# A change to a kernel

A Trainium2 kernel in Tile. Each change is traced through the code before it is run; then its result is given, and at the end why.

## The inputs

From the reference program:

~~~python
D_MODEL = 1024
BATCH = 1
SEQ = 1024
DEPTH = 1
CONV_CH = D_MODEL
CONV_WIDTH = 31
N_HEADS = 16
HEAD_DIM = 64
ATTN_DIM = N_HEADS * HEAD_DIM
DILATION_GROUPS = ((128, 1), (512, 4), (2048, 16))
ATTN_BLOCK = 128
D_FF = 2816
FFN_CONV_WIDTH = 3
EPS = 1e-6
SPLITS = (2 * CONV_CH, 2 * CONV_CH + ATTN_DIM, 2 * CONV_CH + 2 * ATTN_DIM, 2 * CONV_CH + 3 * ATTN_DIM)
IN_COLS = 2 * CONV_CH + 3 * ATTN_DIM + 2 * D_MODEL
kernel_name = "hybrid_conformer_conv_dilated_attn_block"
_drawn_inputs = setup_inputs
def setup_inputs(seed: int = 0) -> dict:
    key = jax.random.key(seed)
    ks = jax.random.split(key, 18)
    f32 = jnp.float32
    def nrm(k, shape, scale):
        return jax.random.normal(k, shape, f32) * scale
    return {
        'x': nrm(ks[0], (BATCH, SEQ, D_MODEL), 1.0),
        'norm1_g': 1.0 + nrm(ks[1], (DEPTH, D_MODEL), 0.1),
        'w_in': nrm(ks[2], (DEPTH, D_MODEL, IN_COLS), D_MODEL ** -0.5),
        'gate_b': nrm(ks[3], (DEPTH, 2 * D_MODEL), 0.02),
        'conv_w': nrm(ks[4], (DEPTH, CONV_WIDTH, CONV_CH), CONV_WIDTH ** -0.5),
        'conv_b': nrm(ks[5], (DEPTH, CONV_CH), 0.02),
        'conv_norm_g': 1.0 + nrm(ks[6], (DEPTH, CONV_CH), 0.1),
        'w_conv_out': nrm(ks[7], (DEPTH, CONV_CH, D_MODEL), CONV_CH ** -0.5),
        'q_norm_g': 1.0 + nrm(ks[8], (DEPTH, HEAD_DIM), 0.1),
        'k_norm_g': 1.0 + nrm(ks[9], (DEPTH, HEAD_DIM), 0.1),
        'w_attn_out': nrm(ks[10], (DEPTH, ATTN_DIM, D_MODEL), ATTN_DIM ** -0.5),
        'w_out': nrm(ks[11], (DEPTH, D_MODEL, D_MODEL), D_MODEL ** -0.5),
        'norm2_g': 1.0 + nrm(ks[12], (DEPTH, D_MODEL), 0.1),
        'w_up': nrm(ks[13], (DEPTH, D_MODEL, 2 * D_FF), D_MODEL ** -0.5),
        'ffn_conv_w': nrm(ks[14], (DEPTH, FFN_CONV_WIDTH, 2 * D_FF), FFN_CONV_WIDTH ** -0.5),
        'ffn_conv_b': nrm(ks[15], (DEPTH, 2 * D_FF), 0.02),
        'w_down': nrm(ks[16], (DEPTH, D_FF, D_MODEL), D_FF ** -0.5),
    }
def setup_inputs(seed=0):
    import zlib
    import numpy as np
    out = dict(_drawn_inputs(seed))
    spreads = {}
    factors = {'gate_b': 8.0, 'conv_b': 4.126, 'q_norm_g': 4.121, 'k_norm_g': 3.58, 'ffn_conv_b': 4.043}
    for name, (base, spread) in spreads.items():
        noise = np.random.default_rng([zlib.crc32(name.encode()), seed]).standard_normal(out[name].shape)
        drawn = base * np.exp(spread * noise) if base else spread * noise
        out[name] = __import__('jax').numpy.asarray(drawn.astype(out[name].dtype))
    for name, factor in factors.items():
        out[name] = (out[name] * factor).astype(out[name].dtype)
    return out
~~~

## The kernel

This version passes the check below. Parts that the changes do not touch are left out, as marked.

~~~python
from collections import deque
from contextlib import ExitStack
import numpy as np
import concourse.bass as bass
import concourse.bacc as bacc
import concourse.tile as tile
from concourse import mybir
from concourse.bass_utils import run_bass_kernel_spmd
from concourse.masks import make_identity
from concourse._compat import with_exitstack
F32 = mybir.dt.float32
F32R = mybir.dt.float32r
AF = mybir.ActivationFunctionType
ALU = mybir.AluOpType
AX = mybir.AxisListType
PSUM = bass.MemoryType.PSUM
DRAM = bass.MemoryType.DRAM
P = 128
D = 1024
T = 1024
KT = D // P
H = 16
DH = 64
DFF = 2816
FT = DFF // P
CW = 31
FW = 3
EPS = 1e-6
LAG = 3
FILL = (1.35, 3.05, 1.6, 1.7, 1.45, 2.7, 1.9, 2.0)
BACK = 5
SHARE = 0.6
COVER = (24, 8, 20)
BY_POOL = (3, 6)
EARLY = 2
WARM = 14
C_CW = 0
C_CB = C_CW + KT * CW
C_CG = C_CB + KT
C_GB = C_CG + KT
C_FW = C_GB + 2 * KT
C_FB = C_FW + 2 * FT * FW
C_QG = C_FB + 2 * FT
C_KG = C_QG + 1
C_N = C_KG + 1
@with_exitstack
def block_kernel(ctx: ExitStack, tc: tile.TileContext, x, xT, w_first, g1, g2, pack, mask,
                 w_ch, w_qkv, w_co, w_ao, w_o, w_up, w_down, out):
    nc = tc.nc
    act, dve, pool, pe, sp = nc.scalar, nc.vector, nc.gpsimd, nc.tensor, nc.sync
    cst = ctx.enter_context(tc.tile_pool(name="cst", bufs=1))
    wp = ctx.enter_context(tc.tile_pool(name="wp", bufs=1))
    psB = ctx.enter_context(tc.tile_pool(name="psB", bufs=4, space=PSUM))
    psA_cm = tc.tile_pool(name="psA", bufs=2, space=PSUM, reuse_waits="tile")
    psA = psA_cm.__enter__()
    dr = ctx.enter_context(tc.tile_pool(name="dr", bufs=1, space=DRAM))
    def big_ps(name):
        return psA.tile([P, T], F32, tag="A", name=name)
    def bank_ps(name):
        return psB.tile([P, 512], F32, tag="B", name=name)
    pk = cst.tile([P, C_N], F32, name="pk")
    ident = cst.tile([P, P], F32, name="ident")
    ones = cst.tile([P, P], F32, name="ones")
    mhalf = cst.tile([P, 8], F32, name="mhalf")
    qkg = cst.tile([P, 1], F32, name="qkg")
    def split(hi, lo, src, by=dve):
        act.activation(hi, src, AF.Copy)
        by.tensor_tensor(out=lo, in0=src, in1=hi.bitcast(F32), op=ALU.subtract)
    def stage(src, name):
        raw = wp.tile([P, 1024], F32, tag="raw", bufs=4, name=f"raw_{name}")
        sp.dma_start(raw.rearrange("p (a b) -> p a b", a=src.shape[1]) if len(src.shape) == 3 else raw, src)
        return raw
    def wsplit(src, name, by=dve):
        hi = wp.tile([P, 1024], F32R, tag="whi", bufs=4, name=f"hi_{name}")[:, : src.shape[1]]
        lo = wp.tile([P, 1024], F32R, tag="wlo", bufs=4, name=f"lo_{name}")[:, : src.shape[1]]
        split(hi, lo, src, by)
        return hi, lo
    def wpiece(src, name, raw=None, by=dve):
        raw = stage(src, name) if raw is None else raw
        hi, lo = wsplit(raw, name, by)
        if len(src.shape) == 3:
            hi = hi.rearrange("p (a b) -> p a b", a=src.shape[1])
            lo = lo.rearrange("p (a b) -> p a b", a=src.shape[1])
        return hi, lo
    def rstd_of(dst, ssq, n, tmp):
        dve.tensor_scalar(tmp, ssq, 1.0 / n, EPS, op0=ALU.mult, op1=ALU.add)
        pool.tensor_tensor(out=dst, in0=tmp, in1=mhalf[:, : tmp.shape[1]], op=ALU.pow)
    def rhs(actT, a, half, k):
        return actT(a, half, k) if callable(actT) else actT[a][half][:, k, :]
    def gemm_half(o, w, actT, half):
        hi, lo = w
        for k in range(KT):
            ah, al = rhs(actT, 0, half, k), rhs(actT, 1, half, k)
            pe.matmul(o, hi[:, k, :], ah, start=(k == 0), stop=False)
            pe.matmul(o, hi[:, k, :], al, start=False, stop=False)
            pe.matmul(o, lo[:, k, :], ah, start=False, stop=(k == KT - 1))
            yield
    def product(o, wh, wl, bh, bl, start):
        for k in range(4):
            pe.matmul(o, wh[:, k, :], bh[:, k, :], start=(start and k == 0), stop=False, skip_group_check=not start)
            pe.matmul(o, wh[:, k, :], bl[:, k, :], start=False, stop=False, skip_group_check=not start)
            end = pe.matmul(o, wl[:, k, :], bh[:, k, :], start=False, stop=(k == 3), skip_group_check=not start)
        return end
    def four(t):
        return t.rearrange("p (a b) -> p a b", b=P)
    def gemm_tok(ps, actT, wpieces, tt, low_last=False):
        half, c0 = tt // 4, (tt % 4) * P
        n = 0
        for part in ((0, 2), (1,)) if low_last else ((0, 1, 2),):
            for k in range(KT):
                hi, lo = wpieces[k // 2]
                ah = rhs(actT, 0, half, k)[:, c0 : c0 + P]
                al = rhs(actT, 1, half, k)[:, c0 : c0 + P]
                for i in part:
                    n += 1
                    l, r = ((ah, hi), (ah, lo), (al, hi))[i]
                    pe.matmul(ps, l, r[:, k % 2, :], start=(n == 1), stop=(n == 3 * KT))
    def spill(dst, src):
        sp.dma_start(dst.bitcast(F32), src.bitcast(F32))
    def fetch(dst, src):
        sp.dma_start(dst.bitcast(F32), src.bitcast(F32))
    dq = [[dr.tile([P, 4, T], F32R, name=f"dq{i}_{a}") for a in range(2)] for i in range(2)]
    dk = [[dr.tile([P, 4, T], F32R, name=f"dk{i}_{a}") for a in range(2)] for i in range(2)]
    dv = [dr.tile([P, 8, 8, P], F32R, name=f"dv{i}") for i in range(2)]
    dgate = [dr.tile([P, T], F32, name=f"dgate{i}") for i in range(16)]
    da = dr.tile([P, KT, T], F32, name="da")
    dain = [dr.tile([P, T], F32, name=f"dain{i}") for i in range(KT)]
    db12 = dr.tile([P, 2, 4, 512], F32R, name="db12")
    dya = [dr.tile([P, T], F32, name=f"dya{i}") for i in range(8)]
    do_ = dr.tile([P, KT, T], F32, name="do")
    dff = [dr.tile([P, T], F32, name=f"dff{i}") for i in range(FT)]
    dx2 = [dr.tile([P, D], F32, name=f"dx2_{i}") for i in range(8)]
    dform = [[dr.tile([P, 1024], F32R, name=f"dform{f}_{i}") for i in range(7)] for f in range(3)]
    HALVES = (slice(0, 512), slice(512, 1024))
    pieces = deque()
    count = [0, 0, 0]
    marks = [0, 0]
    def ask_piece(hi, lo, src):
        pieces.append((hi, lo, src, count[2]))
        count[0] += 1
    half_done = []
    def piece_low():
        while half_done:
            hi, lo, src = half_done.pop()
            dve.tensor_tensor(out=lo, in0=src, in1=hi.bitcast(F32), op=ALU.subtract)
            count[1] += 1
    def piece_high(age=0):
        if pieces and count[2] - pieces[0][3] >= age:
            hi, lo, src, _ = pieces.popleft()
            act.activation(hi, src, AF.Copy)
            half_done.append((hi, lo, src))
    def one_piece():
        piece_low()
        piece_high()
        piece_low()
    def side_steps(hT, da):
        aT = []
        uses = []
        def ask_weights(src, name):
            raw = stage(src, name)
            hi = wp.tile([P, 1024], F32R, tag="whi", bufs=4, name=f"hi_{name}")
            lo = wp.tile([P, 1024], F32R, tag="wlo", bufs=4, name=f"lo_{name}")
            for c in HALVES:
                ask_piece(hi[:, c], lo[:, c], raw[:, c])
            return [t.rearrange("p (a b) -> p a b", a=KT) for t in (hi, lo)]
        def ask_conv(half, k):
            raw = stage(da[:, k : k + 2, half * 512 : half * 512 + 512], f"a{half}{k}")
            for i, c in enumerate(HALVES):
                ask_piece(aT[0][half][:, k + i, :], aT[1][half][:, k + i, :], raw[:, c])
            marks[half] = count[0]
        def gate(c, half):
            def go(w):
                gp = bank_ps(f"gate_{c}_{half}")
                if c in turn and half == 1:
                    if not aT:
                        aT.extend(hb_tiles(hb1, "aT"))
                    ask_conv(0, 2 * turn.index(c))
                steps = gemm_half(gp, w, hT, half)
                for _ in range(KT - 1):
                    yield next(steps)
                next(steps)
                sg = cst.tile([P, 512], F32, tag="f2", bufs=2, name=f"gs_{c}_{half}")
                act.activation(sg, gp, AF.Identity, bias=pk[:, C_GB + c : C_GB + c + 1])
                sp.dma_start(dgate[c][:, half * 512 : half * 512 + 512], sg)
                yield
            uses.append((w_ch[16 + c], f"gt{c}", go))
        def conv_out(c, half):
            def go(w):
                if c < 4 and half == 0:
                    ask_conv(1, 2 * c)
                yp = bank_ps(f"ya_{c}_{half}")
                steps = gemm_half(yp, w, aT, half)
                for _ in range(KT - 1):
                    yield next(steps)
                next(steps)
                ya = cst.tile([P, 512], F32, tag="f2", bufs=2, name=f"ya_{c}_{half}")
                act.activation(ya, yp, AF.Copy)
                (sp if c < 4 else act).dma_start(dya[c][:, half * 512 : half * 512 + 512], ya)
                yield
            uses.append((w_co[c], f"co{c}", go))
        turn = range(12, 16)
        for c in range(EARLY, 12):
            for half in range(2):
                gate(c, half)
        for half in range(2):
            for c in turn:
                gate(c, half)
        for c0 in (0, 4):
            for half in range(2):
                for c in range(c0, c0 + 4):
                    conv_out(c, half)
        keys = list(dict.fromkeys(n for _, n, _ in uses))
        src = {n: w for w, n, _ in uses}
        last = {n: i for i, (_, n, _) in enumerate(uses)}
        got = {}
        for i, (_, n, go) in enumerate(uses):
            while len(got) < min(len(keys), keys.index(n) + 3):
                k = len(got)
                if k >= 4 and last[keys[k - 4]] >= i:
                    break
                w = ask_weights(src[keys[k]], keys[k])
                got[keys[k]] = w, count[0]
            w, need = got[n]
            if n.startswith("co"):
                need = max(need, marks[(i - 32 + 2 * EARLY) // 4 % 2])
            while count[1] < need:
                one_piece()
            yield from go(w)
    def load_split(dst, src, half, name, ks=range(0, KT, 2)):
        for k in ks:
            raw = stage(src[:, k : k + 2, half * 512 : half * 512 + 512], f"{name}{half}{k}")
            split(dst[0][half][:, k : k + 2, :], dst[1][half][:, k : k + 2, :],
                  raw.rearrange("p (a b) -> p a b", a=2))
    edge = ctx.enter_context(tc.tile_pool(name="edge", bufs=1, side="right"))
    edge.tile([P, 248], F32, name="edge")
    hb1_cm = tc.tile_pool(name="hb1", bufs=1, side="right", reuse_waits="tile")
    hb1 = hb1_cm.__enter__()
    def hb_tiles(pl, name):
        t = [[pl.tile([P, KT, 512], F32R, tag=f"hb{a}{h}", name=f"{name}{a}{h}") for a in range(2)]
             for h in range(2)]
        return [[t[h][a] for h in range(2)] for a in range(2)]
    pT_cm = tc.tile_pool(name="phT", bufs=1, side="right", reuse_waits="tile")
    pT = pT_cm.__enter__()
    with tc.tile_pool(name="ph0", bufs=1, reuse_waits="tile") as p0:
        tform = lambda n: pT.tile([P, 2, 4, 512], F32R, tag=n, name=f"h{n}")
        g1c = p0.tile([P, KT], F32, name="g1c")
        act.dma_start(g1c, g1)
        xk = [p0.tile([P, 4, T], F32, name=f"xk{i}") for i in range(2)]
        rows = p0.tile([P, T], F32, name="rows")
        st1 = p0.tile([P, 2, 8], F32, name="st1")
        hu = [[pT.tile([P, 4, T], F32R, tag=f"t{2 * a + i + 1}", name=f"hu{a}{i}") for i in range(2)] for a in range(2)]
        raw1 = [wp.tile([P, 4, 256], F32, tag="raw", bufs=4, name=f"raw1_{n}") for n in range(4)]
        for k0, k1 in ((0, 1), (1, 4), (4, 8)):
            act.dma_start(raw1[k0 // 4][:, k0 % 4 : (k1 - 1) % 4 + 1], w_first[0, :, k0:k1])
        for k in range(KT):
            sp.dma_start(xk[k // 4][:, k % 4], xT[k])
        xt = [hb1.tile([P, 4, T], F32, tag=f"hb{i}1", name=f"xt{i}") for i in range(2)]
        for tt in range(8):
            sp.dma_start(xt[tt // 4][:, tt % 4], x[tt * P : (tt + 1) * P, :])
            if tt in (4, 6):
                sp.dma_start(raw1[tt // 2], w_first[1, :, 2 * tt - 8 : 2 * tt - 4])
        sp.dma_start(pk, pack)
        pool.memset(ones, 1.0)
        make_identity(nc, ident)
        pool.memset(mhalf, -0.5)
        h0 = [hb1.tile([P, KT, 512], F32R, tag=f"hb{a}0", name=f"hT{a}0") for a in range(2)]
        upper = [None, None]
        def hT(a, half, k):
            return upper[k // 4][:, a, k % 4, :] if half else h0[a][:, k, :]
        halves = lambda ps: [ps[:, 0:512], ps[:, 512:1024]]
        sub, add, mul = ALU.subtract, ALU.add, ALU.mult
        tt_ = lambda o, a, b, op: dve.tensor_tensor(out=o, in0=a, in1=b, op=op)
        glu = {(0, half): halves(big_ps(f"glugv_0{half}")) for half in range(2)}
        whl = [[wp.tile([P, 4, 256], F32R, tag=t, bufs=4, name=f"{t}1_{n}") for t in ("whi", "wlo")] for n in range(4)]
        def first_high(c, i, ks):
            act.activation(whl[2 * c + i][0][:, ks], raw1[2 * c + i][:, ks], AF.Copy)
        def first_low(c, i, ks):
            tt_(whl[2 * c + i][1][:, ks], raw1[2 * c + i][:, ks], whl[2 * c + i][0][:, ks].bitcast(F32), sub)
        def first_steps(c, half, k, passes, whiches=(0, 1)):
            i, kk = k // 4, k % 4
            for wa, ha in passes:
                for which in whiches:
                    pe.matmul(glu[c, half][which], whl[2 * c + i][wa][:, kk, which * P : which * P + P],
                              hu[ha][i][:, kk, half * 512 : half * 512 + 512],
                              start=(k == 0 and (wa, ha) == (0, 0)), stop=(k == 7 and (wa, ha) == (0, 1)))
        def glu_end(c, half):
            hs = slice(half * 512, half * 512 + 512)
            sg = cst.tile([P, 512], F32, tag="f2", bufs=2, name=f"sg_{c}_{half}")
            tt_(sg, glu[c, half][0], rows[:, hs], mul)
            act.activation(sg, sg, AF.Sigmoid)
            tt_(sg, glu[c, half][1], sg, mul)
            tt_(sg, sg, rows[:, hs], mul)
            sp.dma_start(dain[c][:, hs], sg)
        view = lambda i, half: xk[i][:, :, half * 512 : half * 512 + 512]
        def b_split(i, half):
            if half:
                upper[i] = hb1.tile([P, 2, 4, 512], F32R, tag=f"hb{i}1", name=("b12", "b22")[i])
                hi, lo = upper[i][:, 0], upper[i][:, 1]
            else:
                hi, lo = (h0[a][:, 4 * i : 4 * i + 4] for a in range(2))
            return act.activation(hi, view(i, half), AF.Copy), tt_(lo, view(i, half), hi.bitcast(F32), sub)
        ENG = mybir.EngineType
        HH, HL, LH = ((0, 0),), ((0, 1),), ((1, 0),)
        with tc.manual_schedule(engines={ENG.Activation, ENG.DVE, ENG.PE}):
            warm = bank_ps("warm")
            for i in range(WARM):
                pe.matmul(warm[:, 0:P], ones, ones, start=True, stop=True)
            for k in range(KT):
                i, ks = k // 4, slice(k % 4, k % 4 + 1)
                first_high(0, i, ks)
                act.activation(hu[0][i][:, k % 4], xk[i][:, k % 4], AF.Copy, scale=g1c[:, k : k + 1])
                first_low(0, i, ks)
                dve.scalar_tensor_tensor(out=hu[1][i][:, k % 4], in0=xk[i][:, k % 4], scalar=g1c[:, k : k + 1],
                                         in1=hu[0][i][:, k % 4].bitcast(F32), op0=mul, op1=sub)
                for passes in (HH, LH, HL):
                    for half in range(2):
                        first_steps(0, half, k, passes)
            def square(tt):
                v = xt[tt // 4][:, tt % 4]
                if tt % 2:
                    dve.scalar_tensor_tensor(out=v, in0=v, scalar=1.0, in1=v, op0=mul, op1=mul,
                                             accum_out=st1[:, 0, tt : tt + 1])
                else:
                    act.activation(v, v, AF.Square, accum_out=st1[:, 0, tt : tt + 1])
            for tt in range(6):
                square(tt)
            every = slice(0, 4)
            for i in range(2):
                first_high(1, i, every)
                square(6 + i)
                first_low(1, i, every)
            rstd_of(st1[:, 1], st1[:, 0], D, st1[:, 0])
            early = [wpiece(w_ch[16 + c], f"gt{c}") for c in range(EARLY)]
            glu[1, 0] = [bank_ps(f"glugv_10{which}") for which in range(2)]
            for k in range(KT):
                first_steps(1, 0, k, HH + LH + HL, (0,))
            spread = [bank_ps(f"psr1_{half}") for half in range(2)]
            for tt in range(8):
                pe.transpose(spread[tt // 4][:, tt % 4 * P : tt % 4 * P + P],
                             st1[:, 1, tt : tt + 1].to_broadcast([P, P]), ident)
            for k in range(KT):
                first_steps(1, 0, k, HH + LH + HL, (1,))
            for half in range(2):
                act.activation(rows[:, half * 512 : half * 512 + 512], spread[half], AF.Copy)
            for k in range(KT):
                dve.scalar_tensor_tensor(out=xk[k // 4][:, k % 4], in0=xk[k // 4][:, k % 4], scalar=g1c[:, k : k + 1],
                                         in1=rows, op0=mul, op1=mul)
            b_split(0, 0)
            glu_end(1, 0)
            b_split(1, 0)
            glu[1, 1] = [bank_ps(f"glugv_11{which}") for which in range(2)]
            for which in range(2):
                for k in range(KT):
                    first_steps(1, 1, k, HH + LH + HL, (which,))
            b_split(0, 1)
            ends = b_split(1, 1)
        spill(db12, upper[0])
        def pair_weights(c):
            v = stage(w_ch[c], f"v{c}")
            return v, wsplit(v, f"v{c}", dve if c < 4 else pool)
        def pair_first(xz, w):
            for i, o in enumerate(xz):
                b = [h0[a][:, 4 * i : 4 * i + 4] for a in range(2)]
                product(o, four(w[0])[:, 4 * i : 4 * i + 4], four(w[1])[:, 4 * i : 4 * i + 4], *b, True)
        def pair_sums(c, v):
            g = stage(w_ch[8 + c], f"g{c}")
            s = wp.tile([P, 1024], F32, tag="raw", bufs=4, name=f"s12_{c}")
            a11, a12, a21, a22 = v[:, 0:512], v[:, 512:], g[:, 0:512], g[:, 512:]
            s1, s2 = s[:, 0:512], s[:, 512:]
            by = dve if c == 2 else pool
            add_ = lambda o, a, b, op: by.tensor_tensor(out=o, in0=a, in1=b, op=op)
            add_(s1, a21, a22, ALU.add)
            add_(s2, s1, a11, ALU.subtract)
            sw = wsplit(s, f"s12_{c}", by)
            add_(a21, a11, a21, ALU.subtract)
            gw = wsplit(g, f"s3g_{c}", by)
            add_(a12, a12, s2, ALU.subtract)
            return [four(t) for t in sw], [four(t) for t in gw], [four(t) for t in wsplit(a12, f"s4_{c}", by)]
        def early_gate(c, w, half):
            gp = bank_ps(f"gate_{c}_{half}")
            for _ in gemm_half(gp, w, hT, half):
                pass
            sg = cst.tile([P, 512], F32, tag="f2", bufs=2, name=f"gs_{c}_{half}")
            act.activation(sg, gp, AF.Identity, bias=pk[:, C_GB + c : C_GB + c + 1])
            sp.dma_start(dgate[c][:, half * 512 : half * 512 + 512], sg)
        with tc.issue_after(ends[0].ins), tc.issue_after(ends[1].ins):
            for c in range(EARLY):
                for half in range(2):
                    early_gate(c, early[c], half)
                if c == 0:
                    glu_end(0, 0)
                    glu_end(0, 1)
                    glu_end(1, 1)
            psA_cm.__exit__(None, None, None)
            psC_cm = tc.tile_pool(name="psC", bufs=1, space=PSUM, reuse_waits="tile")
            psC = psC_cm.__enter__()
            psT_cm = tc.tile_pool(name="psT", bufs=2, space=PSUM, reuse_waits="tile")
            psT = psT_cm.__enter__()
            turn_ps = lambda name: psT.tile([P, 512], F32, tag="qt", name=name)
            forms = {}
            def form_high(n, src):
                forms[n] = tform(n)
                act.activation(forms[n][:, 0], src, AF.Copy)
            def form_low(n, src):
                tt_(forms[n][:, 1], src, forms[n][:, 0].bitcast(F32), sub)
            r11, r21, r12, r22 = (view(i, half) for half in range(2) for i in range(2))
            tt_(r22, r22, r12, sub)
            tt_(r12, r12, r11, sub)
            tt_(r11, r22, r11, add)
            form_high("t2", r11)
            form_high("t1", r12)
            form_low("t2", r11)
            form_high("t3", r22)
            form_low("t1", r12)
            tt_(r21, r21, r11, sub)
            form_low("t3", r22)
            form_high("t4", r21)
            form_low("t4", r21)
        v1, w1 = pair_weights(2)
        xz1 = [turn_ps(f"uxz_1{i}") for i in range(2)]
        pair_first(xz1, w1)
        v2, w2 = pair_weights(3)
        xz2 = [bank_ps(f"uxz_2{i}") for i in range(2)]
        pair_first(xz2, w2)
        dve.tensor_tensor(out=qkg, in0=pk[:, C_QG : C_QG + 1], in1=pk[:, C_KG : C_KG + 1], op=ALU.mult)
        dve.tensor_scalar(qkg, qkg, DH ** -0.5, None, op0=ALU.mult)
        uring = hb1.tile([P, 2, 2, T], F32, tag="hb01", name="uring")
        fb = {n: (t[:, 0], t[:, 1]) for n, t in forms.items()}
        fb["b22"] = (upper[1][:, 0], upper[1][:, 1])
        def pair_rest(c, xz, sw, gw, s4):
            uv, ug = uring[:, c % 2, 0], uring[:, c % 2, 1]
            (X, Z), Y = xz, bank_ps(f"uy_{c}")
            p5 = cst.tile([P, 512], F32, tag="f2", bufs=2, name=f"up5_{c}")
            t0, t1 = slice(0, 512), slice(512, 1024)
            (sh, sl), (gh, gl) = sw, gw
            act.activation(uv[:, t0], X, AF.Copy)
            dve.tensor_tensor(out=uv[:, t0], in0=Z, in1=uv[:, t0], op=add)
            product(X, sh[:, 4:8], sl[:, 4:8], *fb["t2"], False)
            act.activation(uv[:, t1], X, AF.Copy)
            product(Y, sh[:, 0:4], sl[:, 0:4], *fb["t1"], True)
            act.activation(p5, Y, AF.Copy)
            product(X, gh[:, 0:4], gl[:, 0:4], *fb["t3"], False)
            dve.tensor_tensor(out=ug[:, t1], in0=X, in1=p5, op=add)
            product(Y, *s4, *fb["b22"], False)
            dve.tensor_tensor(out=uv[:, t1], in0=Y, in1=uv[:, t1], op=add)
            product(X, gh[:, 4:8], gl[:, 4:8], *fb["t4"], False)
            act.activation(ug[:, t0], X, AF.Sigmoid)
            act.activation(ug[:, t1], ug[:, t1], AF.Sigmoid)
            dve.tensor_tensor(out=uv, in0=uv, in1=ug, op=ALU.mult)
            sp.dma_start(dain[c], uv)
        ready = deque([(xz1, *pair_sums(2, v1))])
        for c in range(2, 8):
            pair_rest(c, *ready.popleft())
            if c == 2:
                ready.append((xz2, *pair_sums(3, v2)))
            elif c + 1 < 8:
                v, w = pair_weights(c + 1)
                xz = [(bank_ps if c % 2 == 0 else turn_ps)(f"uxz_{c + 1}{i}") for i in range(2)]
                pair_first(xz, w)
                ready.append((xz, *pair_sums(c + 1, v)))
    pT_cm.__exit__(None, None, None)
    with tc.tile_pool(name="ph1", bufs=1, reuse_waits="tile") as p1, ExitStack() as rest:
        pc = rest.enter_context(tc.tile_pool(name="phc", bufs=1, reuse_waits="tile"))
        p1a_cm = tc.tile_pool(name="ph1a", bufs=1, side="right", reuse_waits="tile")
        p1a = p1a_cm.__enter__()
        t4 = lambda name, dt=F32: p1a.tile([P, 1024], dt, tag="t4", bufs=3, name=name)
        upper[0] = hb1.tile([P, 2, 4, 512], F32R, tag="hb01", name="b12_again")
        fetch(upper[0], db12)
        sqacc = p1.tile([P, T], F32, tag="sqacc", bufs=1, name="sqacc")
        far = p1.tile([P, T], F32, name="prod0")
        apad = []
        for c in range(8):
            a = (p1 if c < 3 else pc).tile([P, CW - 1 + T], F32, name=f"apad_{c}")
            pool.memset(a[:, : CW - 1], 0.0)
            sp.dma_start(a[:, CW - 1 :], dain[c])
            apad.append(a)
        def conv_branch():
            part = pc.tile([P, T], F32, name="part")
            prods = [far, *(pc.tile([P, T], F32, name=f"prod{i}") for i in (1, 2))]
            w = lambda c, j: pk[:, C_CW + c * CW + j : C_CW + c * CW + j + 1]
            bias = lambda c: pk[:, C_CB + c : C_CB + c + 1]
            def by_pool(c):
                a = apad[c]
                act.activation(part, a[:, 0:T], AF.Identity, scale=w(c, 0), bias=bias(c))
                for j in range(1, CW):
                    act.activation(prods[j % 3], a[:, j : j + T], AF.Copy, scale=w(c, j))
                    pool.tensor_tensor(out=a[:, CW - 1 :] if j == CW - 1 else part, in0=prods[j % 3], in1=part,
                                       op=ALU.add)
            def by_dve(c):
                a = apad[c]
                work = psC.tile([P, T], F32, tag="C", name=f"work_{c}")
                dve.tensor_scalar(work, a[:, 0:T], w(c, 0), bias(c), op0=ALU.mult, op1=ALU.add)
                for j in range(1, CW):
                    dve.scalar_tensor_tensor(out=a[:, CW - 1 :] if j == CW - 1 else work, in0=a[:, j : j + T],
                                             scalar=w(c, j), in1=work, op0=ALU.mult, op1=ALU.add)
                return work
            def squares_in(c, sq):
                if c == 0:
                    act.activation(sqacc, apad[c][:, CW - 1 :], AF.Square)
                else:
                    act.activation(sq, apad[c][:, CW - 1 :], AF.Square)
                    dve.tensor_tensor(out=sqacc, in0=sqacc, in1=sq, op=ALU.add)
            for c in range(8):
                if c in BY_POOL:
                    by_pool(c)
                else:
                    squares_in(c, by_dve(c))
            for i, c in enumerate(BY_POOL):
                squares_in(c, prods[i % 2])
            return [a[:, CW - 1 :] for a in apad]
        sqs = [p1a.tile([P, 8, DH + 1], F32, name=f"sq_{i}") for i in range(2)]
        for t in sqs:
            pool.memset(t[:, :, DH:], EPS)
        def qkv_head(ch, tt, ps):
            kind, g8 = ch % 3, ch // 3
            psv = ps.rearrange("p (h d) -> p h d", h=8)
            if kind == 2:
                vt = t4(f"v_{ch}_{tt}", F32R).rearrange("p (h s d) -> p h s d", h=8, s=2)
                split(vt[:, :, 0, :], vt[:, :, 1, :], psv)
                spill(dv[g8][:, :, tt, :], vt.rearrange("p h s d -> p h (s d)"))
                return None
            sq = sqs[tt % 2]
            ss = p1.tile([P, 8], F32, tag="ss8", bufs=4, name=f"ss8_{ch}_{tt}")
            rs = p1.tile([P, 8], F32, tag="rs8", bufs=4, name=f"rs8_{ch}_{tt}")
            act.activation(sq[:, :, :DH], psv, AF.Square, scale=DH ** -0.5)
            dve.tensor_reduce(out=ss, in_=sq, axis=AX.X, op=ALU.add)
            pool.tensor_tensor(out=rs, in0=ss, in1=mhalf, op=ALU.pow)
            qn = p1a.tile([P, 512], F32, tag="qn", bufs=4, name=f"qn_{ch}_{tt}")
            dve.tensor_tensor(out=qn.rearrange("p (h d) -> p h d", h=8), in0=psv,
                              in1=rs.unsqueeze(2).to_broadcast([P, 8, DH]), op=ALU.mult)
            return ch, tt, qn
        def qkv_tail(ch, tt, qn):
            kind, g8 = ch % 3, ch // 3
            pt = turn_ps(f"qt_{ch}_{tt}")
            for j in range(4):
                pe.transpose(pt[:, j * P : (j + 1) * P], qn[:, j * P : (j + 1) * P], ident)
            qh = p1a.tile([P, 512], F32R, tag="qh", bufs=2, name=f"qh_{ch}_{tt}")
            ql = p1a.tile([P, 512], F32R, tag="ql", bufs=2, name=f"ql_{ch}_{tt}")
# ... lines 539 to 548 left out
        for ch in range(6):
            kind, g8 = ch % 3, ch // 3
            wpieces = [wpiece(w_qkv[kind * 2 + g8, :, 2 * j : 2 * j + 2, :], f"qkv{ch}_{j}", by=pool) for j in range(4)]
            for tt in range(8):
                ps = bank_ps(f"qkv_{ch}_{tt}")
# ... lines 554 to 559 left out
        assert all(t is None for t in tails)
        p1a_cm.__exit__(None, None, None)
        p2i_cm = tc.tile_pool(name="ph2i", bufs=1, side="right", reuse_waits="tile")
        p2i = p2i_cm.__enter__()
        def head(h):
            hp, r, g8 = h // 2, (h % 2) * DH, h // 8
            q = p2i.tile([P, T], F32R, tag="q", bufs=2, name=f"q_{h}")
            kh = p2i.tile([P, T], F32R, tag="kh", bufs=2, name=f"kh_{h}")
            kl = p2i.tile([P, T], F32R, tag="kl", bufs=2, name=f"kl_{h}")
            m = p2i.tile([P, T], F32, tag="m", bufs=2, name=f"m_{h}")
            for s in range(2):
                fetch(q[s * DH : (s + 1) * DH, :], dq[g8][s][r : r + DH, hp % 4, :])
                fetch(kh[s * DH : (s + 1) * DH, :], dk[g8][0][r : r + DH, hp % 4, :])
                fetch(kl[s * DH : (s + 1) * DH, :], dk[g8][1][r : r + DH, hp % 4, :])
            sp.dma_start(m, mask[h])
            return q, kh, kl, m
        tiles = {0: head(0)}
        gates = side_steps(hT, da)
        def cover(n):
            for _ in range(n):
                next(gates)
                one_piece()
# ... lines 582 to 586 left out
        rs8 = p1.tile([P, 8], F32, name="crs8")
        cs8 = p1.tile([P, 8], F32, name="css8")
# ... lines 589 to 604 left out
    psA = ctx.enter_context(tc.tile_pool(name="psA2", bufs=2, space=PSUM, reuse_waits="tile"))
    with tc.tile_pool(name="ph2", bufs=1, reuse_waits="tile") as p2:
        vals = {}
        def values(h):
            vals[h] = p2.tile([P, 8, P], F32R, tag="v", bufs=2, name=f"v_{h}")
            fetch(vals[h], dv[h // 8][:, h % 8, :, :])
        def score(h, tiles, i):
# ... lines 612 to 617 left out
            pt = p2.tile([P, nk], F32, tag=f"p{i}", bufs=1, name=f"p_{h}_{i}")
            st = p2.tile([P, 32], F32, tag="st", bufs=4, name=f"st_{h}_{i}")
# ... lines 620 to 623 left out
        def powers(pt, st):
            act.activation(pt, pt, AF.Exp, bias=st[:, 0:1], scale=-1.0, accum_out=st[:, 1:2])
        def share(pt, st):
            dve.reciprocal(st[:, 2:3], st[:, 1:2])
            pool.tensor_scalar(pt, pt, st[:, 2:3], 1.0, op0=ALU.mult, op1=ALU.mult)
        def flip(h, half, pts, kt):
            q0 = max(0, kt - half * 4)
            pp = bank_ps(f"pp_{h}_{half}_{kt}")
            for qb in range(q0, 4):
                pe.transpose(pp[:, qb * P : (qb + 1) * P], pts[qb][:, kt * P : (kt + 1) * P], ident)
            ph = p2.tile([P, 512], F32R, tag="ph", bufs=4, name=f"ph_{h}_{half}_{kt}")
            pl = p2.tile([P, 512], F32R, tag="pl", bufs=4, name=f"pl_{h}_{half}_{kt}")
            c = slice(q0 * P, 512)
            split(ph[:, c], pl[:, c], pp[:, c])
            return kt, ph, pl, c
        outs, opairs = {}, {}
        def weigh(h, half, v, kt, ph, pl, c):
            nkt = half * 4 + 4
            if kt == 0:
                outs[h, half] = bank_ps(f"o_{h}_{half}")
            o = outs[h, half]
            pe.matmul(o[:, c], v[:, kt, :], ph[:, c], start=(kt == 0), stop=False)
            pe.matmul(o[:, c], v[:, kt, :], pl[:, c], start=False, stop=(kt == nkt - 1))
            return (h, half) if kt == nkt - 1 else None
        def result(h, half):
            r = (h % 2) * DH
            if h % 2 == 0 and half == 0:
                opairs[h // 2] = p2.tile([P, T], F32, tag="op", bufs=2, name=f"op_{h}")
            opair, o = opairs[h // 2], outs.pop((h, half))
            cs = slice(half * 512, half * 512 + 512)
            tmp = p2.tile([P, 512], F32, tag="ot", bufs=2, name=f"ot_{h}_{half}")
            act.activation(tmp[r : r + DH, :], o[DH:P, :], AF.Copy)
            dve.tensor_tensor(out=opair[r : r + DH, cs], in0=o[0:DH, :], in1=tmp[r : r + DH, :], op=ALU.add)
            if h % 2 == 1:
                sp.dma_start(do_[:, h // 2, cs], opair[:, cs])
        credit = [0.0]
        def fill(n):
            credit[0] += n
            while credit[0] >= 1.0:
                credit[0] -= 1.0
                next(gates, None)
        slots = [(h, half, n) for h in range(H) for half in range(2) for n in range(4)]
# ... lines 666 to 668 left out
        ENG = mybir.EngineType
        with tc.manual_schedule(engines={ENG.Activation, ENG.DVE, ENG.PE}):
            pend = []
            for at in range(len(slots) + BACK + 1):
                count[2] += 1
                cur = slots[at] if at < len(slots) else None
                rate = FILL[at % 8] if cur else 4
                if cur is not None:
                    h, half, n = cur
# ... lines 678 to 710 left out
    hb2 = ctx.enter_context(tc.tile_pool(name="hb2", bufs=1, reuse_waits="tile"))
    p3_cm = tc.tile_pool(name="ph3", bufs=1, reuse_waits="tile")
    p3 = p3_cm.__enter__()
    if True:
# ... lines 715 to 719 left out
        gb2 = p3.tile([P, D], F32, name="gb2")
        sp.dma_start(gb2, bass.AP(tensor=g2.tensor, offset=g2.offset, ap=[[0, P], [1, D]]))
        def merge(c, w, half, between=None):
            cs = slice(half * 512, half * 512 + 512)
            gg = p3.tile([P, 3, 512], F32, tag="e", bufs=3, name=f"gg_{c}_{half}")
# ... lines 725 to 742 left out
        def wo_piece(j, i, behind=None):
            raw = stage(w_o[j, :, 2 * i : 2 * i + 2, :], f"wo{j}_{i}")
            hi = wp.tile([P, 1024], F32R, tag="whi", bufs=4, name=f"hi_wo{j}_{i}")
            lo = wp.tile([P, 1024], F32R, tag="wlo", bufs=4, name=f"lo_wo{j}_{i}")
            high_ = act.activation(hi, raw, AF.Copy)
            low_ = dve.tensor_tensor(out=lo, in0=raw, in1=hi.bitcast(F32), op=ALU.subtract)
            if behind is not None:
                behind.enter_context(tc.issue_after(high_.ins))
                behind.enter_context(tc.issue_after(low_.ins))
            return [t.rearrange("p (a b) -> p a b", a=2) for t in (hi, lo)]
        wo_first = []
        for c0 in (0, 4):
            ws = [wpiece(w_ao[c], f"ao{c}", ao_raw.pop(0) if ao_raw else None) for c in range(c0, c0 + 4)]
            for half in range(2):
                for c in range(c0, c0 + 4):
# ... lines 758 to 764 left out
        def forms_ahead(f):
            v = stage(w_up[f], f"fv{f}")
            r = hb2.tile([P, 4, 1024], F32R, tag="hb00" if f == 2 else "hb10", name=f"formr{f}")
            if f < 2:
                g = stage(w_up[FT + f], f"fg{f}")
                t = hb2.tile([P, 4, 1024], F32R, tag=f"hb{f}1", name=f"form{f}")
# ... lines 771 to 795 left out
        ss2 = p3.tile([P, 8, 2], F32, name="ss2")
        def transpose_raw(src, tt):
            th, c0 = tt // 4, (tt % 4) * P
            for kh in range(2):
                ps = bank_ps(f"tq_{tt}_{kh}")
                for j in range(4):
                    pe.transpose(ps[:, j * P : (j + 1) * P], src[:, 2 * kh, j * P : (j + 1) * P], ident)
                act.activation(raws[th][:, kh, :, c0 : c0 + P], ps.rearrange("p (a b) -> p a b", a=4), AF.Copy)
        def split_lefts():
            for kh in range(2):
                for q in (slice(0, 2), slice(2, 4)):
                    split(lefts[kh][:, 0, q, :], lefts[kh][:, 1, q, :], raws[0][:, kh, q, :])
        def wo_tile(j, tt, wpieces):
            x2 = p3.tile([P, 3, 512], F32, tag="e", bufs=3, name=f"x2_{j}_{tt}")
            sp.dma_start(x2[:, j], x[tt * P : (tt + 1) * P, j * 512 : j * 512 + 512])
            if j == 1:
                sp.dma_start(x2[:, 0], dx2[tt][:, 0:512])
            ps = bank_ps(f"wo_{j}_{tt}")
            gemm_tok(ps, mT, wpieces, tt)
            return x2, ps
        def wo_add(j, tt, x2, ps):
            dve.tensor_tensor(out=x2[:, j], in0=ps, in1=x2[:, j], op=ALU.add)
            sp.dma_start(dx2[tt][:, j * 512 : j * 512 + 512], x2[:, j])
            act.activation(ps, x2[:, j], AF.Square, accum_out=ss2[:, tt, j : j + 1])
        def wo_rstd(tt):
            s1 = p3.tile([P, 2], F32, tag="s1", bufs=2, name=f"s1_{tt}")
            dve.tensor_tensor(out=s1[:, 0:1], in0=ss2[:, tt, 0:1], in1=ss2[:, tt, 1:2], op=ALU.add)
            rstd_of(s1[:, 1:2], s1[:, 0:1], D, s1[:, 0:1])
            return s1
        def wo_scaled(x2, s1):
            dve.scalar_tensor_tensor(out=x2[:, 0:3:2], in0=x2[:, 0:2], scalar=s1[:, 1:2],
                                     in1=gb2.rearrange("p (a b) -> p a b", a=2), op0=ALU.mult, op1=ALU.mult)
# ... lines 828 to 833 left out
        raws = [hb2.tile([P, 2, 4, 512], F32, tag=f"hb{a}0", name=f"h2raw{a}") for a in range(2)]
        lefts = [hb2.tile([P, 2, 4, 512], F32R, tag=f"hb{a}1", name=f"h2left{a}") for a in range(2)]
# ... lines 836 to 845 left out
        def up_weights(f):
            v = stage(w_up[f], f"uv{f}")
            return v, wsplit(v, f"uv{f}")
        def up_half(o, w, i):
            product(o, four(w[0])[:, 4 * i : 4 * i + 4], four(w[1])[:, 4 * i : 4 * i + 4], *left[i], True)
        def up_first(f, w):
            xz = big_ps(f"xz_{f}")
            for i in range(2):
                up_half(xz[:, i * 512 : i * 512 + 512], w, i)
            return xz
        def up_sums(f, v):
            g = stage(w_up[FT + f], f"ug{f}")
            s = wp.tile([P, 1024], F32, tag="raw", bufs=4, name=f"s12_{f}")
            a11, a12, a21, a22 = v[:, 0:512], v[:, 512:], g[:, 0:512], g[:, 512:]
            s1, s2 = s[:, 0:512], s[:, 512:]
            dve.tensor_tensor(out=s1, in0=a21, in1=a22, op=ALU.add)
            dve.tensor_tensor(out=s2, in0=s1, in1=a11, op=ALU.subtract)
            sw = wsplit(s, f"s12_{f}")
            dve.tensor_tensor(out=a21, in0=a11, in1=a21, op=ALU.subtract)
            gw = wsplit(g, f"s3g_{f}")
            dve.tensor_tensor(out=a12, in0=a12, in1=s2, op=ALU.subtract)
            return [four(t) for t in sw], [four(t) for t in gw], a12
        def fetched(f, i, name):
            hi = wp.tile([P, 1024], F32R, tag="whi", bufs=4, name=f"hi_{name}{f}")
            lo = wp.tile([P, 1024], F32R, tag="wlo", bufs=4, name=f"lo_{name}{f}")
            fetch(hi, dform[f][i])
            fetch(lo, dform[f][i + 1])
            return hi, lo
        def fetched4(f):
            hi = wp.tile([P, 1024], F32R, tag="whi", bufs=4, name=f"hi_s4_{f}")[:, 0:512]
            lo = wp.tile([P, 1024], F32R, tag="wlo", bufs=4, name=f"lo_s4_{f}")[:, 0:512]
            fetch(hi, dform[f][4][:, 0:512])
            fetch(lo, dform[f][4][:, 512:])
            return hi, lo
        cols = (slice(0, 256), slice(256, 512))
        sub, add = ALU.subtract, ALU.add
        def high(n, src, q):
            act.activation(blocks[n][:, 0, :, q], src, AF.Copy)
        def low(n, src, q):
            dve.tensor_tensor(out=blocks[n][:, 1, :, q], in0=src, in1=blocks[n][:, 0, :, q].bitcast(F32), op=sub)
        ENG = mybir.EngineType
        with tc.manual_schedule(engines={ENG.Activation, ENG.DVE, ENG.PE}):
# ... lines 888 to 913 left out
            t1 = [view(wp.tile([P, 1024], F32, tag="raw", bufs=4, name=f"cb_t1_{i}")) for i in range(2)]
            xc = wp.tile([P, 1024], F32, tag="raw", bufs=4, name="xc")
            hb1_cm.__exit__(None, None, None)
            p4r_cm = tc.tile_pool(name="ph4r", bufs=1, side="right", reuse_waits="tile")
            p4r = p4r_cm.__enter__()
            t3 = [view(p4r.tile([P, 1024], F32, tag="st", bufs=2, name=f"cb_t3_{i}")) for i in range(2)]
            blocks = {n: p4r.tile([P, 2, 4, 512], F32R, name=f"blk_{n}") for n in ("t1", "t3", "t2")}
# ... lines 921 to 939 left out
            p4_cm = tc.tile_pool(name="ph4", bufs=1, reuse_waits="tile")
            p4 = p4_cm.__enter__()
            for n in ("b22", "t4"):
                blocks[n] = p4.tile([P, 2, 4, 512], F32R, name=f"blk_{n}")
# ... lines 944 to 963 left out
            X, Z = xz0[:, 0:512], xz0[:, 512:1024]
            Y = bank_ps("y_0")
            product(Y, sh[:, 0:4], sl[:, 0:4], *blk["t1"], True)
            p5 = cst.tile([P, 512], F32, tag="f2", bufs=2, name="p5_0")
# ... lines 968 to 977 left out
            u0 = hb2.tile([P, 4, T], F32, tag="hb00", name="u_0")
# ... lines 979 to 988 left out
    if True:
# ... lines 990 to 1002 left out
        def up_rest(f, xz, sw, gw, s4):
            u = hb2.tile([P, 4, T], F32, tag=f"hb{f % 2}0", name=f"u_{f}")
            uv, ug = u[:, 0], u[:, 1]
            p5 = cst.tile([P, 512], F32, tag="f2", bufs=2, name=f"p5_{f}")
            X, Z = xz if f == 2 else (xz[:, 0:512], xz[:, 512:1024])
            Y = bank_ps(f"y_{f}")
# ... lines 1009 to 1025 left out
        HF, G = FT // 2, 2
        groups = [range(f, min(f + G, HF)) for f in range(0, HF, G)]
        def wload(k, j, fs, pl):
            raw = pl.tile([P, G * 512], F32, tag="raw" if pl is wp else "wr", bufs=4,
                          name=f"wr{k}{j}_{fs[0]}")[:, : len(fs) * 512]
            sp.dma_start(raw.rearrange("p (f d) -> p f d", d=512),
                         w_down[k * HF + fs[0] : k * HF + fs[-1] + 1, :, j * 512 : j * 512 + 512].rearrange("f p d -> p f d"))
            return raw
        early, rooms, rooms0 = [], [], []
        for f in range(FT):
            if f == FT - 1:
                for a, fs in enumerate(groups[:2]):
                    e = hb2.tile([P, 4, 1024], F32R, tag=f"hb{a}1", name=f"early{a}")
# ... lines 1039 to 1042 left out
                    split(e[:, 1], e[:, 2], e[:, 0].bitcast(F32))
                    early.append((e[:, 1], e[:, 2]))
                split(*rooms, wload(0, 0, groups[1], wp))
                split(*rooms0, wload(0, 0, groups[0], wp))
# ... lines 1047 to 1059 left out
    with tc.tile_pool(name="ph5", bufs=1, reuse_waits="tile") as p5_:
        keep3 = {}
        xs_ = [big_ps(f"dx_{n}") for n in range(2)]
        X = [t[:, h * 512 : h * 512 + 512] for t in xs_ for h in range(2)]
        Y = [bank_ps(f"dy_{n}") for n in range(4)]
        def gload(k, half, fs, dst=None):
            raw = dst if dst is not None else p5_.tile([P, G * 512], F32, tag="gr", bufs=4, name=f"gr{k}{half}_{fs[0]}")
            for i, f in enumerate(fs):
                sp.dma_start(raw[:, i * 512 : i * 512 + 512], dff[k * HF + f][:, half * 512 : half * 512 + 512])
            return raw[:, : len(fs) * 512]
        def gsplit(src, name):
            n = src.shape[1]
            hi = p5_.tile([P, G * 512], F32R, tag="gh", bufs=4, name=f"gh_{name}")[:, :n]
            lo = p5_.tile([P, G * 512], F32R, tag="gl", bufs=4, name=f"gl_{name}")[:, :n]
            split(hi, lo, src)
            return hi, lo
        def mac(banks, g, w, nf, start, stop, only=None):
            (gh, gl), (wh, wl) = g, w
            for n in range(4) if only is None else only:
                for i in range(nf):
                    c = slice(i * 512 + n * P, i * 512 + n * P + P)
                    d = slice(i * 512, i * 512 + 512)
                    for m, (a, b) in enumerate(((gh, wh), (gh, wl), (gl, wh))):
                        pe.matmul(banks[n], a[:, c], b[:, d], start=(start and i == 0 and m == 0),
                                  stop=(stop and i == nf - 1 and m == 2), skip_group_check=True)
        sub, add = ALU.subtract, ALU.add
        tt = lambda o, a, b, op: dve.tensor_tensor(out=o, in0=a, in1=b, op=op)
        def residual(half, n, j):
            r = p5_.tile([P, 512], F32, tag="res", bufs=4, name=f"res_{half}_{n}_{j}")
            sp.dma_start(r, dx2[half * 4 + n][:, j * 512 : j * 512 + 512])
            return r
        def hold(name, banks, rs):
            for n in range(4):
                tt(keep3[name][n], banks[n], rs[n], add)
        first2 = []
        for fs in groups:
# ... lines 1096 to 1099 left out
            with tc.issue_after(last_u.ins) if fs is groups[-2] else ExitStack():
                g = early.pop(0) if early else gsplit(gload(0, 0, fs), f"b11_{fs[0]}")
                first2.append((g, rooms0 if fs is groups[0] else rooms if fs is groups[1] else wsplit(w, f"a11_{fs[0]}")))
            if fs is groups[1]:
# ... lines 1104 to 1108 left out
        def emit(o, half, n, j):
            sp.dma_start(out[(half * 4 + n) * P : (half * 4 + n + 1) * P, j * 512 : j * 512 + 512], o)
        ha = hb2.tile([P, 8, 512], F32, tag="hb01", name="held_a")
        hb = hb2.tile([P, 8, 512], F32, tag="hb11", name="held_b")
# ... lines 1113 to 1115 left out
        SP = 8 * 512
        kept = {n: (hb2.tile([P, SP], F32, tag=f"hb{i}0", name=f"{n}a"), p5_.tile([P, HF * 512 - SP], F32, name=f"{n}b"))
                for i, n in enumerate(("s2", "t2"))}
        def part(n, fs):
            a, b = fs[0] * 512, (fs[-1] + 1) * 512
            return kept[n][0][:, a:b] if b <= SP else kept[n][1][:, a - SP : b - SP]
# ... lines 1122 to 1149 left out
        def finish(name, banks, half, j, n):
            k = keep3[name][n]
            tt(k, banks[n], k, add)
            emit(k, half, n, j)
# ... lines 1154 to 1182 left out
_NAMES = ["x", "xT", "w_first", "g1", "g2", "pack", "mask", "w_ch", "w_qkv", "w_co", "w_ao", "w_o", "w_up", "w_down"]
def _mask():
    dist = np.arange(P)[:, None] + 896 - np.arange(T)[None, :]
    cnt = ((dist <= 128).astype(np.int64) + ((dist % 4 == 0) & (dist <= 512)) + (dist % 16 == 0)) * (dist >= 0)
    base = np.where(cnt > 0, np.log(np.maximum(cnt, 1)), 0.0)
    slopes = 2.0 ** (-8.0 * np.arange(1, H + 1) / H)
    m = base[None] - slopes[:, None, None] * dist[None]
    return np.where(cnt[None] > 0, m, -1e30).astype(np.float32)
def _layout(a):
# ... lines 1192 to 1198 left out
    pack = np.concatenate([
# ... lines 1200 to 1203 left out
        np.tile(a["q_norm_g"][0], 2)[:, None], np.tile(a["k_norm_g"][0], 2)[:, None],
    ], axis=1)
    return {
# ... lines 1207 to 1212 left out
        "mask": _mask(),
        "w_ch": np.concatenate([col(w_in[:, :2048], 16), col(w_in[:, 5120:], 16)]),
        "w_qkv": row(w_in[:, 2048:5120], 6),
        "w_co": col(a["w_conv_out"][0], 8),
# ... lines 1217 to 1221 left out
def kernel(**inputs):
    arrays = _layout(inputs)
    nc = bacc.Bacc("TRN2", target_bir_lowering=False, num_devices=1, dynamic_dma_scratch_size=1024)
    args = [nc.dram_tensor(n, arrays[n].shape, mybir.dt.from_np(arrays[n].dtype), kind="ExternalInput").ap()
            for n in _NAMES]
    out = nc.dram_tensor("out", (T, D), F32, kind="ExternalOutput").ap()
    with tile.TileContext(nc, schedule_with_timeline_sim=True) as tc:
        block_kernel(tc, *args, out)
    r = run_bass_kernel_spmd(nc, [arrays], core_ids=[0])
    return r.results[0]["out"].reshape(1, T, D)
~~~

## The check

Each version is built for the chip and then run in the instruction-level simulator with its race detector on. The run must end, and the outputs must be finite and agree with the reference within bounds. A version can fail by a data race, a semaphore race, a deadlock, NaN or inf, wrong values, a read of memory that it has not written, or a refusal by the build. The simulator fills memory that was never written with NaN and refuses most reads of bytes that still belong to an earlier tile. Tile gives a tile its slot at its first write; tiles of one tag take their slots in the order in which the code first writes them, while other ready work may be reordered; a deadlock over slots is found when the kernel is built.

## Change 1, to the kernel above

~~~diff
--- before.py
+++ after.py
@@ -27,12 +27,12 @@
 FW = 3
 EPS = 1e-6
 LAG = 3
-FILL = (1.35, 3.05, 1.6, 1.7, 1.45, 2.7, 1.9, 2.0)
+FILL = (1.30, 2.94, 1.56, 1.64, 1.38, 2.59, 1.82, 1.90)
 BACK = 5
 SHARE = 0.6
 COVER = (24, 8, 20)
 BY_POOL = (3, 6)
-EARLY = 2
+EARLY = 3
 WARM = 14
 C_CW = 0
 C_CB = C_CW + KT * CW
@@ -330,7 +330,7 @@
                 square(6 + i)
                 first_low(1, i, every)
             rstd_of(st1[:, 1], st1[:, 0], D, st1[:, 0])
-            early = [wpiece(w_ch[16 + c], f"gt{c}") for c in range(EARLY)]
+            early = [wpiece(w_ch[16 + c], f"gt{c}") for c in range(2)]
             glu[1, 0] = [bank_ps(f"glugv_10{which}") for which in range(2)]
             for k in range(KT):
                 first_steps(1, 0, k, HH + LH + HL, (0,))
@@ -384,6 +384,7 @@
             act.activation(sg, gp, AF.Identity, bias=pk[:, C_GB + c : C_GB + c + 1])
             sp.dma_start(dgate[c][:, half * 512 : half * 512 + 512], sg)
         with tc.issue_after(ends[0].ins), tc.issue_after(ends[1].ins):
+            early += [wpiece(w_ch[16 + c], f"gt{c}") for c in range(2, EARLY)]
             for c in range(EARLY):
                 for half in range(2):
                     early_gate(c, early[c], half)
~~~

### Trace

1. The diff, hunk by hunk.
   - `FILL` gets eight smaller rates. `EARLY` goes from 2 to 3, and is read at `range(EARLY, 12)`, at `marks[(i - 32 + 2 * EARLY) // 4 % 2]` and in the early gate loop.
   - The first `early` list is pinned to `range(2)`.
   - `early += [...range(2, EARLY)]` adds `gt2` inside the `issue_after` block. It takes one slot each of `raw`, `whi` and `wlo`; gates `(2,0)` and `(2,1)` add two uses each of tag `B` and tag `f2`, and write `dgate[2]`.

2. Who writes each gate? The early loop writes `dgate[0..2]`, and `side_steps` runs `range(3, 12)` and then 12 to 15. Each of the 16 gates is written once per half, with `w_ch[16 + c]` and bias column `C_GB + c`. The loop reads `early[0..2]`, and the list has three entries before the loop starts.

3. Does the `raw` ring hold? It has four slots, first written as `raw1_0..3`, then `gt0`, `gt1`, `gt2`. `gt2` takes a slot such as `raw1_2`'s, last read by `first_low(1, 0, every)`, which is earlier code. Next, `v2` can take `raw1_3`'s slot and `v3` `gt0`'s; `g` and `s12_2` then need `gt1`'s and `gt2`'s, both freed by their splits. No release here depends on a later tile.

4. Could `gt2` in `whi`/`wlo` lock up? The four `whl` pairs come first. `gt0` and `gt1` take slots 0 and 1, freed when the chunk-0 products end. `gt2` needs `whl[2]`'s slot, read last by `first_steps(1, 1, k, ..., (1,))` at k=3. Those matmuls are written before the `b_split` that gives `ends`, and they need nothing from `gt2`. Its `act.activation` and `dve.tensor_tensor` sit behind `ends` on their own engines, and `ends` needs neither. `w1` of `pair_weights(2)` then takes `whl[3]`'s slot, and `w2` a slot released by the first early gate. That chain runs forward only. Had `gt2` stayed in the manual block before chunk 1's products, the slot would have been a cycle; placed after, it is not.

5. Are banks and `f2` short? At `early_gate(0, 0)`, `glugv_11` holds two of the four `B` banks; two remain for `gate_0_0` and `gate_0_1`. After c=0 the code emits `glu_end(1, 1)`, which frees the pair, so gates 1 and 2 rotate over four. Each `f2` tile of these gates and of `glu_end` ends with its DMA. `psA` closes after the loop, as before. The gate-2 operands are `h0` for half 0 and `upper[0..1]` for half 1, both filled by `b_split` earlier; the in-place `tt_(r22, ...)` changes only `xk`.

6. Do indices in `side_steps` agree? Uses before `conv_out`: 9·2 + 8 = 26 = 32 − 2·3. First `conv_out` has i=26: (26−26)//4 = 0, `marks[0]`. At i=30 it is 1, at i=34 it is 2%2=0, and the last, i=41, gives 3%2=1. Correct halves.

7. Does the lookahead still respect four weight slots? `gt12` is now key 9. At `gt13`, half 0, k=12 is `gt15`, whose slot partner is key 8, `gt11`, already finished. At `gt14`, k=13 is `co0`, partner `gt12`, whose last use lies ahead, so `break` holds it. After `gt12` half 1, `co0` may load. A uniform shift in key number changes none of these differences.

8. Does `aT` overwrite live `hT`? `ask_conv(0, ...)` starts at `gate(12, 1)`, i=22, after all four half-0 turn gates; it writes tags `hb00` and `hb10`, no longer read. `ask_conv(1, ...)` starts at i=26, after every gate. The start step is 22·8 = 176; `COVER` sums to 52, so it falls well inside attention, with `da` long written in code order, unless the left-out cover lines call more.

9. Is the generator used up in time? Work falls from 44·8=352 steps to 42·8=336, that is 16. The rates sum to 15.13 against 15.75 per eight slots, so 128 slots supply 242.08 against 252, about 10 less. The tail rate of 4 is unchanged. So supply falls by less than work, whatever covers or a drain in the left-out lines add. `next(gates, None)` tolerates an early end, and forced `one_piece` calls meet every `need`.

10. Forecast: no fault was found. The riskiest new access is the write of `gt2` into a `whi` slot that chunk 1 was using; it closes because `early +=` stands after the manual block, behind `ends`, with all of that slot's reads already emitted. What is left over is unseen drain and schedule lines. A pass is expected.

Verdict before the run: it passes the check (chance of passing: 88 in 100).

### Result

The version passed the check.

## Why change 1 passed

A near version deadlocked:

~~~text
DeadlockException: Deadlock detected!
Tile hi_gt2_412 (needed by I-414, InstActivation from kernel.py::67) is waiting for a slot of tag 'whi' of pool 'wp' (bufs=4); all of that tag's slots are held by hi_gt0_400, hi_gt1_406, whi1_2_235, whi1_3_237.
Tile s12_2_832 (needed by I-833, InstTensorTensor from kernel.py::371) is waiting for a slot of tag 'raw' of pool 'wp' (bufs=4); all of that tag's slots are held by raw_g2_830, raw_gt2_410, raw_v2_763, raw_v3_795.
Tile glugv_110_496 (needed by I-498, InstMatmult from kernel.py::283) is waiting for a slot of tag 'B' of pool 'psB' (bufs=4); all of that tag's slots are held by glugv_100_416, glugv_101_417, psr1_0_442, psr1_1_443.
[cut]
~~~

From that version to this one:

~~~diff
--- before.py
+++ after.py
@@ -331,5 +331,5 @@
                 first_low(1, i, every)
             rstd_of(st1[:, 1], st1[:, 0], D, st1[:, 0])
-            early = [wpiece(w_ch[16 + c], f"gt{c}") for c in range(EARLY)]
+            early = [wpiece(w_ch[16 + c], f"gt{c}") for c in range(2)]
             glu[1, 0] = [bank_ps(f"glugv_10{which}") for which in range(2)]
             for k in range(KT):
@@ -385,4 +385,5 @@
             sp.dma_start(dgate[c][:, half * 512 : half * 512 + 512], sg)
         with tc.issue_after(ends[0].ins), tc.issue_after(ends[1].ins):
+            early += [wpiece(w_ch[16 + c], f"gt{c}") for c in range(2, EARLY)]
             for c in range(EARLY):
                 for half in range(2):
~~~

The likeliest place to break is the slot of tag `whi` (`bufs=4`) that `hi_gt2` must take. In both versions it follows `whi1_0..3`, `hi_gt0` and `hi_gt1`, so it needs the slot of `whi1_2`, which chunk 1's matmuls still read: last `first_steps(1, 1, k, HH + LH + HL, (which,))` at k = 3.

The near version split `gt2` inside `manual_schedule`, before those matmuls. Its message has I-414, an activation, waiting for `whi` held by `hi_gt0`, `hi_gt1`, `whi1_2`, `whi1_3`, and I-498, a matmul, waiting for tag `B` held by `glugv_100`, `glugv_101`, `psr1_0`, `psr1_1`. By the code, `psr1` is freed by the `act.activation(rows...)` copies, and the `glugv_10` pair by `glu_end(1, 0)`, which also needs `rows`. Both are written after I-414 in an order that the block fixes for Activation, so the cycle closes. The `s12_2` line is likely a consequence, since `raw_gt2` is held until that split runs.

Here `early += ...` stands after the block, under `issue_after(ends[0].ins)` and `issue_after(ends[1].ins)`. The readers of `whi1_2` come earlier and need nothing of `gt2`. The deciding rule, from the code and the message: an instruction waiting for a slot must not precede, in a fixed engine order, work that the slot's release needs.

On a chip. No chip run of this version is shown, and a pass in the simulator leaves that open.

The trace in hindsight. The forecast was right. Step 4 decided it: it named the slot of `whl[2]`, its last reader at k=3, and the cycle that the earlier placement would make, which the near run then showed with `whi1_2` still among the holders. Step 3's `raw` order agrees with the holders `raw_g2`, `raw_gt2`, `raw_v2`, `raw_v3`. Recounted: 26 uses before `conv_out`, 42 × 8 = 336 steps, rates summing to 15.13 and 15.75, 242.08 and 252. Steps 8 and 9 rested partly on the left-out lines that call `cover` and `fill`; the pass settles the doubt that the generator might write `aT` too early.

To carry over. When one more tile of a ring is added inside a manually ordered block, find the tile whose slot it takes and check that its last reader needs nothing issued later on the new writer's engine, following PSUM slots as well.
